# A change to a kernel

A Trainium2 kernel in raw Bass. Each change is traced through the code before it is run; then its result is given, and at the end why.

## The inputs

From the reference program:

~~~python
D_MODEL = 2048
BATCH = 1
SEQ = 256
DEPTH = 1
CTX_LEN = 256
GRID_W = 64
N_MIXERS = 3
MIXER_NA = 0
MIXER_GMLP = 1
MIXER_CONV = 2
NA_HEADS = 16
HEAD_DIM = D_MODEL // NA_HEADS
WIN_H = 8
WIN_W = 16
QROWS = 2
GM_WIDTH = 2 * D_MODEL
GM_GROUPS = 16
GM_GROUP_DIM = GM_WIDTH // GM_GROUPS
GM_CHUNK = 128
FFN_DIM = 5504
N_MOD = 6
EPS = 1e-6
H_A = 8
DQK_A = 128
DV_A = 256
D_A = H_A * DV_A
QK_A = H_A * DQK_A
CHUNK = 64
CONV_K = 4
H_B = 16
D_NOPE = 128
D_ROPE = 64
D_HQK = D_NOPE + D_ROPE
D_VB = 128
D_B = H_B * D_VB
Q_LORA = 512
KV_LORA = 512
Q_BLOCK = 128
ROPE_THETA = 10000.0
NEG_INF = -1e30
SPLIT_SIZES = (QK_A, QK_A, D_A, D_A, H_A, H_A, D_A, Q_LORA, KV_LORA, D_ROPE, D_B, D_MODEL, D_MODEL)
N_IN = sum(SPLIT_SIZES)
_drawn_inputs = setup_inputs
def setup_inputs(seed=0):
    out = dict(first_inputs(seed))
    for name, value in second_inputs(seed + 1).items():
        if name != "x":
            out[name + "_2"] = value
    return out
def setup_inputs(seed=0):
    import zlib
    import numpy as np
    out = dict(_drawn_inputs(seed))
    spreads = {}
    factors = {'norm_mix_g': 8.0,
     'b_ada': 2.739,
     'na_q_g': 8.0,
     'na_k_g': 8.0,
     'na_rpb': 8.0,
     'ffn_conv_b': 8.0,
     'norm_g_2': 8.0,
     'mlstm_norm_g_2': 8.0,
     'q_lat_g_2': 8.0,
     'kv_lat_g_2': 8.0,
     'q_norm_g_2': 8.0,
     'k_norm_g_2': 8.0}
    for name, (base, spread) in spreads.items():
        noise = np.random.default_rng([zlib.crc32(name.encode()), seed]).standard_normal(out[name].shape)
        drawn = base * np.exp(spread * noise) if base else spread * noise
        out[name] = __import__('jax').numpy.asarray(drawn.astype(out[name].dtype))
    for name, factor in factors.items():
        out[name] = (out[name] * factor).astype(out[name].dtype)
    return out
~~~

## The kernel

This version passes the check below. Parts that the changes do not touch are left out, as marked.

~~~python
import numpy as np
import concourse.bass as bass
import concourse.mybir as mybir
F32 = mybir.dt.float32
F32R = mybir.dt.float32r
I32 = mybir.dt.int32
ALU = mybir.AluOpType
ACT = mybir.ActivationFunctionType
AX = mybir.AxisListType.X
T = 256
D = 2048
KC = 16
KB = 1024
NEG = -1.0e30
EPS = 1e-6
ADA_W = 1024
NRAW = 5
FIRST = (156, 160, 164, 168, 186, 195, 199, 203)
NCH = 8
NSPL = 3
NB = 4
TOKENS = ("v", "v2", "mv", "sig", "silu", "out", "mix", "mixb", "wa", "wb", "lat", "qr", "qn", "kn", "wo", "down0",
          "down1", "wout")
TWO_PI = 2 * np.pi
MAGIC = 12582912.0
def turn_parts():
    parts, rem = [], TWO_PI
    for bits in (5, 17):
        parts.append(float(np.round(rem * 2.0 ** bits) / 2.0 ** bits))
        rem -= parts[-1]
    return parts + [float(np.float32(rem))]
TURN = turn_parts()
SECOND = ((("sig", 0), ("sig", 1), ("sig", 2),
# ... lines 34 to 38 left out
UP_PASS = ((0, 22, 0, 22), (22, 43, 22, 21))
class Waits:
    def __init__(self, engine):
        self.engine, self.seen = engine, {}
    def wait_ge(self, sem, val):
        if val > self.seen.get(id(sem), 0):
            self.seen[id(sem)] = val
            self.engine.wait_ge(sem, val)
class Chain:
    def __init__(self, sem):
        self.sem, self.n = sem, 0
    def up(self):
        self.n += 1
        return 1
def mat_tiles(w, segs, k0=0, nk=KC):
    width = sum(s[1] for s in segs)
    step = max(1, 1024 // width)
    return [("mat", w, k, min(step, k0 + nk - k), segs) for k in range(k0, k0 + nk, step)]
def chunk_tiles(c):
    return [("chunk", "w_ada", k, 2, [(256 * c, 256), (D + 256 * c, 256)]) for k in range(0, KC, 2)]
def ada_tiles(col):
    return [("ada", "w_ada", k, 1, [(col, ADA_W)]) for k in range(KC)]
def weave(a, b):
    out, n = [], 0
    for i, t in enumerate(a):
        out.append(t)
        while n < len(b) and n * len(a) < (i + 1) * len(b):
            out.append(b[n])
            n += 1
    return out
def products():
    out = []
    def add(name, g, w, segs, k0=0, nk=KC):
        out.append((name, g, k0, nk, mat_tiles(w, segs, k0, nk)))
# ... lines 73 to 112 left out
    def __init__(self, kind, n, p=-1, k=0, m=0, c=0, opens=False, closes=False, first=False, last=False):
        self.kind, self.n, self.p, self.k, self.m, self.c = kind, n, p, k, m, c
        self.opens, self.closes, self.first, self.last = opens, closes, first, last
class Program:
# ... lines 117 to 146 left out
        self.landed, count, before = [], [0] * slots, [None] * slots
# ... lines 148 to 182 left out
    def idle(self, name, n):
        for i in range(n):
            self.at[name, i, 0] = len(self.steps)
            self.steps.append(Step("idle", len(self.steps)))
    def early(self, c):
        for half in range(2):
            self.at["early", c, half] = len(self.steps)
            self.steps.append(Step("early", c, k=half))
    def done(self, name, g):
        p = self.of[name, g]
        return self.tile0[p] + len(self.prods[p][4])
    def put(self, where, plus, job, key, phase, uses=0):
        self.side[self.at[where] + plus].append((job, key, phase, uses))
    def count(self):
        n, u = {}, 0
        for pieces in self.side:
            for job, key, phase, uses in pieces:
                if (job, phase) not in n:
                    n[job, phase] = 0
                self.order[job, key, phase] = n[job, phase]
                n[job, phase] += 1
                if uses:
                    self.use[job, key, phase] = u
                    u += uses
def schedule():
    P = Program()
# ... lines 209 to 248 left out
        after = ("q", g + 1, 0) if g < 7 else ("wo", 0, 0)
# ... lines 250 to 271 left out
    def turned(name, g, at, plus):
        P.put(at, plus, "turned", (name, g), 0, 1)
        P.put(at, plus + 1, "turned", (name, g), 1)
    def residual(name, nxt, plus, norm):
        for g in range(4):
            at, n = ((name, g + 1, 0), plus) if g < 3 else (nxt, 0 if norm else plus)
            P.put(at, n, "res", (name, g), 0)
            if norm:
                P.put(at, n, "square", (norm, g), 0)
                if g == 2:
                    P.put(at, n + 3, "presum", norm, 0)
    def normed(z, at, nxt):
        P.put(at, 0, "warm", z, 0)
        P.put(at, 0, "norm", z, 0)
        for i in range(3):
            P.put(at, 0, "scale", (z, i), 0)
        for i, n in enumerate((-1, -1, -1, 0, 2, 4, 6, 8)):
            where, plus = (at, 0) if n < 0 else (nxt, n)
            P.put(where, plus, "turned", ("x" + z, i), 0, 2 if i == 0 else 1)
            P.put(where, plus, "turned", ("x" + z, i), 1)
            if i < 5:
                P.put(where, plus, "scale", (z, i + 3), 0)
# ... lines 294 to 320 left out
        after = ("mqk", g + 1, 0) if g < 3 else ("sig", 0, 0)
# ... lines 322 to 327 left out
    after = {x: seq[i + 1] for i, x in enumerate(seq[:-1])}
# ... lines 329 to 352 left out
        turned("ha", i, ("mix", 3, 0), min(2 * i, 14))
    for g in range(4):
        P.put(("mixb", g + 1, 0) if g < 3 else ("wa", 0, 0), 0, "mix", ("mixb", g), 0)
    for i in range(8):
        turned("ob", i, ("wa", 0, 0), min(2 * i + 1, 14))
    for g in range(4):
        P.put(("wa", g + 1, 0) if g < 3 else ("wb", 0, 0), 0, "wa_out", g, 0)
    for g in range(4):
        nxt = ("wb", g + 1, 0) if g < 3 else ("wout", 0, 0)
        P.put(nxt, 0, "wb_out", g, 0)
        for i in range(2):
            turned("y", 2 * g + i, nxt, 4 + 2 * i)
        P.put(("wout", g + 1, 0) if g < 3 else ("end", 0, 0), 0, "out", g, 0)
    P.count()
    return P
SEMS = ("energy", "energy_row", "energy_sq", "rx", "early", "v_pe", "v_sum", "ada_sel", "cond", "const", "xload", "cload", "pad", "bias0", "bias1", "convw", "pos", "stored", "silu_c", "hi", "lo", "used",
        "ada_pe", "ada_dv", "ada_row", "side", "side0", "side1", "side2", "side3", "out0", "out1",
        "dve", "act", "pool", "xtload", "gbias", "res", "xsq", "xr", "scaled0", "scaled1", "xf_hi", "xh_hi", "xlo", "sel", "k_r", "k_rh", "k_rl", "q_hi", "k_hi", "k_lo", "mod_t", "mod_hi", "mod_lo", "gain", "scales", "maxed", "exped", "weighed",
        "o_hi", "biased", "masked", "l_mask", "q_sq", "k_sq", "rq",
        "centre", "gated_f", "glu", "u_hi", "conv", "h_hi", "h_lo",
        "rope", "tables", "kr_raw", "kr_tok", "kr_rot", "gate_a", "gate_b", "gate_d", "lat_sq", "lat_r", "lat0_hi",
        "lat1_hi", "m_centre", "m_qk", "m_a", "m_e", "m_den", "m_sq", "m_r", "qr_sq", "q_rope",
        "qn_sq", "kn_sq", "q_tok", "k_tok", "l_max", "l_exp", "l_sum", "gated", "ha_hi", "ob_hi",
        "mv_ones", "grow", "zeros", "y_part", "y", "y_hi", "xo")
def build(nc, I, out):
    P = schedule()
    plan, steps = P.plan, P.steps
    base = 16512
    def at(name, shape, dt, kb):
        return nc.alloc_sbuf_tensor_at(name, shape, dt, offset=base + int(kb * KB))
    S = {n: nc.alloc_semaphore("s_" + n) for n in SEMS}
    s_raw = [nc.alloc_semaphore(f"s_raw{i}") for i in range(NRAW + len(FIRST))]
# ... lines 385 to 388 left out
    X = at("X", [128, KC, T], F32, 44)
    XT = at("XT", [128, 2, D], F32, 44)
    ada_acc = [at(f"ada_acc{i}", [128, ADA_W], F32, 60 + 4 * i) for i in range(2)]
    CSP = at("CSP", [128, KC, 32], F32, 60)
    AR = [at(f"AR{i}", [128, 512], F32, 62 + 2 * i) for i in range(2)]
    used = [68]
    def const(name, shape, dt=F32):
        n = int(np.prod(shape[1:])) * 4
        t = at(name, shape, dt, used[0])
        used[0] += ((n + 31) // 32 * 32) / KB
        assert used[0] <= 74, (name, used[0])
        return t
    ident = const("ident", [128, 128])
    ones = const("ones", [128, 128])
    means = const("means", [128, 7])
    sel = const("sel", [128, 2])
    m2048, m512, m256, m192, m128 = (means[:, n:n + 1] for n in range(5))
    na_mask = const("na_mask", [128, 64])
    caus_q = const("caus_q", [128, 128])
    caus_k = const("caus_k", [128, 128])
    freq = const("freq", [128, 32])
    grows = const("grows", [128, 2, 64])
    MOD = const("MOD", [128, 6, KC])
    MODC = const("MODC", [128, 2, KC])
    bada = const("bada", [128, 6, KC])
    CS = const("CS", [128, 2, KC])
    gmix = const("gmix", [128, KC])
    gffn = const("gffn", [128, KC])
    gqk = const("gqk", [128, 2])
    g2 = const("g2", [128, KC])
    mg = const("mg", [128, KC])
    glat = const("glat", [128, 2, 4])
    gn = const("gn", [128, 2])
# ... lines 422 to 426 left out
    cw2 = const("cw2", [128, 4, 16])
    gb = const("gb", [8, 2])
# ... lines 429 to 431 left out
    RQ = const("RQ", [128, 2, 8])
# ... lines 433 to 439 left out
    CV = const("CV", [128, 3, 8])
# ... lines 441 to 443 left out
    SEL = at("SEL", [128, 4, 128], F32R, 74)
    KV, KY, KA = (at(f"K{n}", [128, T], F32, 44 + i) for i, n in enumerate("VYA"))
    KRL = at("KRL", [128, 2, T], F32R, 47)
    XHL = at("XHL", [128, 2, KC, 512], F32R, 76)
    XC = at("XC", [128, KC, T], F32, 140)
    OHL = at("OHL", [128, 2, KC, T], F32R, 140)
    QH = [at(f"QH{i}", [128, 2, T], F32R, 172 + 10 * i) for i in range(2)]
    QL = [at(f"QL{i}", [128, 2, T], F32R, 49 + 2 * i) for i in range(2)]
    KBf = [at(f"KB{i}", [128, 2, 512], F32, 174 + 10 * i) for i in range(2)]
    KL = [at(f"KL{i}", [128, 2, 512], F32R, 174 + 10 * i) for i in range(2)]
    KH = at("KH", [128, 2, 512], F32R, 53)
    VB = [at(f"VB{i}", [128, 4, T], F32, 178 + 10 * i) for i in range(2)]
    SB = [at(f"SB{i}", [128, 512], F32, 192 + 2 * i) for i in range(2)]
    BH = [at(f"BH{i}", [128, 6, 64], F32, 196 + 1.5 * i) for i in range(2)]
    PT = at("PT", [128, 4, T], F32, 199)
    SQ = [at(f"SQ{i}", [128, 512], F32, 203 + 2 * i) for i in range(2)]
    RX = at("RX", [128, 512], F32, 190)
    RV = [at(f"RV{i}", [128, 512], F32, 180 + 2 * i) for i in range(2)]
    ESQ = [at(f"ESQ{i}", [128, 512], F32, 164 + 2 * i) for i in range(4)]
    NT = [at(f"NT{i}", [128, 4, T], F32, 172 + 4 * i) for i in range(2)]
    MT = [at(f"MT{i}", [128, T], F32, 180 + i) for i in range(6)]
    EV = [at(f"EV{i}", [128, 2, T], F32, kb) for i, kb in enumerate((178, 66, 172, 192))]
    padt = at("padt", [120, 2, 128], F32, 192)
    rpbt = at("rpbt", [120, 2, 31], F32, 194)
    GATE = {"wo": at("G1", [128, D], F32, 108), "down0": at("G2", [128, D], F32, 192)}
    GATE["down1"] = GATE["down0"]
    RTMP = at("RTMP", [128, 2, 512], F32, 182)
    HN = {"f": at("HNF", [128, 2, D], F32, 124), "h": at("HNH", [128, 2, D], F32, 166)}
    MTF = [at(f"MTF{i}", [128, 2, T], F32, 186 + 2 * i) for i in range(2)]
    FHL = at("FHL", [128, KC, 2, T], F32R, 76)
    HID = at("HID", [128, 2, 22, T], F32R, 108)
    fcw = at("fcw", [128, 86, 3], F32, 152)
    fcb = at("fcb", [128, 86], F32, 153.25)
    CA = [at(f"CA{i}", [128, 2, T], F32, 154 + 2 * i) for i in range(2)]
    UP = [at(f"UP{i}", [128, 2, T], F32, 158 + 2 * i) for i in range(2)]
    CE = [at(f"CE{i}", [128, T], F32, 162 + i) for i in range(2)]
    HHL = at("HHL", [128, 2, KC, T], F32R, 76)
    LAT = at("LAT", [128, 2, 2, 4, T], F32R, 108)
    HA = at("HA", [128, 2, D], F32, 124)
    OB = at("OB", [128, 2, D], F32, 140)
    MQK = [at(f"MQK{i}", [128, 4, T], F32, 156 + 4 * i) for i in range(2)]
    MV = [at(f"MV{i}", [128, 2, 2, T + 1], F32, 164 + 5 * i) for i in range(2)]
    LQN = [at(f"LQN{i}", [128, 4, T], F32, 156 + 16 * i) for i in range(2)]
    LKN = [at(f"LKN{i}", [128, 4, T], F32, 160 + 16 * i) for i in range(2)]
    LV = [at(f"LV{i}", [128, 2, 512], F32, 164 + 16 * i) for i in range(2)]
    LQR = [[at(f"LQR{i}{n}", [128, 2, T], F32, kb) for n, kb in enumerate(kbs)] for i, kbs in enumerate(((168, 74), (184, 205)))]
    LKR = [at(f"LKR{i}", [128, 2, T], F32, 170 + 16 * i) for i in range(2)]
    LTMP = at("LTMP", [128, 2, 512], F32, 174)
    LJUNK = at("LJUNK", [128, 2, 512], F32, 192)
    MA = at("MA", [128, 2, 128], F32, 185)
    ME = at("ME", [128, 384], F32, 186)
    MP = at("MP", [128, 384], F32, 188)
    MSQ = at("MSQ", [128, 2, T], F32, 189.5)
    LS = at("LS", [128, 3, 128], F32, 188)
    LP = at("LP", [128, 3, 128], F32, 189.5)
    QKT = at("QKT", [128, 2, 4, 128], F32, 191)
    QRT = at("QRT", [128, 2, 4, 64], F32, 195)
    QRR = at("QRR", [128, 2, 4, 64], F32, 197)
    RT = at("RT", [128, 2, 4, 64], F32, 199)
    KRH = at("KRH", [128, 2, 4, 64], F32, 201)
    RA, RB = (at(f"R{n}", [128, 2, 2, 64], F32, 203 + i) for i, n in enumerate("AB"))
    KRR, KR1, KR2, KROT = (at(f"KR{n}", [128, 2, 64], F32, kb) for n, kb in zip("R12T", (205, 205.5, 206, 207)))
    KRF = at("KRF", [64, T], F32, 186)
# ... lines 507 to 509 left out
    CSN = [at(f"CSN{i}", [128, 2, 32], F32, 188.5 + i / 2) for i in range(2)]
    GROW = at("GROW", [128, T], F32, 196)
    RG = [at(f"RG{i}", [128, 2, 512], F32, 60 + 4 * i) for i in range(2)]
    VHL = at("VHL", [128, 2, KC, T], F32R, 156)
    WHL = at("WHL", [128, 2, KC, T], F32R, 76)
    GA = at("GA", [128, 2, D], F32, 108)
    GB = at("GB", [128, 2, D], F32, 124)
    PG = [nc.alloc_psum_tensor(f"PG{i}", [128, 2, 512], F32) for i in range(2)]
    PS = [nc.alloc_psum_tensor(f"PS{i}", [128, 512], F32) for i in range(NB)]
    PX = PS[3]
    pad_dram = nc.dram_tensor("pad_rpb", [16 * 15 * 128 + 256], F32)
    def xready(z, k):
        u = use("turned", ("x" + z, k // 2), 0)
        return emptied(u + k) if k < 2 else emptied(u)
    def bank(u):
        return PS[u % NB]
    def use(job, key, phase, more=0):
        return P.use[job, key, phase] + more
    def emptying(u):
        return S[f"side{u % NB}"]
    def free(u):
        return emptying(u), u // NB + (u % NB < 3)
    def full(u):
        return S["side"], u + 1
    def emptied(u):
        return emptying(u), u // NB + 1 + (u % NB < 3)
    def nth(job, key, phase):
        return P.order[job, key, phase] + 1
    def turn(name, g):
        return g if name == "k" and g < 2 else P.of[name, g] + 1
    def out_sem(name, g):
        return S[f"out{turn(name, g) % 2}"]
    def out_done(name, g):
        if name == "v" and g < 2:
            return S["side2"], 1
        return out_sem(name, g), turn(name, g) // 2 + 1
    def result(name, g):
        return PG[turn(name, g) % 2]
    def q_result(g):
        return result("q", g)[:, 0, :]
    def product_done(name, g):
        if name == "k" and g < 2:
            return S["early"], g + 1
        return S["used"], P.done(name, g)
    def v_full(c, j):
        return (S["v_pe"], 3 * c + j + 1) if j < 3 else (S["used"], 2 * c + 2)
    def q_squares(g):
        return ESQ[g] if g < 2 else SQ[0]
    def k_squares(g, j):
        return ESQ[2 + j] if g == 1 else SQ[j]
    def mod_done(z, c):
        return S["mod_lo"], nth("mod", (z, c), 1)
    def gate_cols(name, g):
        return GATE[name][:, 512 * g:512 * g + 512]
    def gate_done(name, g):
        return emptied(use("ada_red", (4 if name == "wo" else 6) + g // 2, 0, g % 2))
    def flat(a):
        return a.rearrange("p a n -> p (a n)")
    def quad(a):
        return a.rearrange("p (a c) n -> p a (c n)", a=2)
    def two(a):
        return a.rearrange("p (a n) -> p a n", a=2)
    def cols4(a, g):
        return a[:, :, 512 * g:512 * g + 512]
# ... lines 574 to 576 left out
    def rev(tile, off, dims):
        return bass.AP(tile, off + 63, dims + [[-1, 64]])
    def raw_of(i):
        t = plan[i]
        return raw[P.slot[i]][:, 0:t[3] * sum(s[1] for s in t[4])]
    def weights(step):
        t = P.prods[step.p][4][step.m - P.tile0[step.p]]
        n = sum(s[1] for s in t[4])
        m = step.m % NSPL
        return (x[m][:, step.c * n:step.c * n + n] for x in (wh, wl))
    def norm_source(z, j):
        return (XC if z == "c" else X)[:, 4 * j:4 * j + 4, :]
    def rx(z):
        return RX[:, T:2 * T] if z == "c" else RX[:, 0:T]
    def mod_to(z, c):
        o = T * (z == "c")
        return XHL[:, 0, c, o:o + T], XHL[:, 1, c, o:o + T]
    def shift(z, c):
        return (MOD if z == "x" else MODC)[:, 0, c:c + 1]
    consts = ((ident, "ident"), (means, "means"), (sel, "sel"), (na_mask, "na_mask"), (caus_q, "caus_q"),
              (caus_k, "caus_k"), (freq, "freq"), (bada, "b_ada"), (gmix, "g_mix"), (gffn, "g_ffn"),
              (gqk, "g_qk"), (g2, "g_in"), (mg, "g_ml"), (glat, "g_lat"), (gn, "g_nope"), (grows, "g_rope"),
              (cw2, "conv2"), (gb, "gate_b"), (rpbt, "rpb"))
    const_done = (S["const"], 16 * len(consts))
    def sync(sp):
        w = Waits(sp)
        sp.dma_start(X[:, :, :], I["xT"].rearrange("(c p) t -> p c t", p=128)).then_inc(S["xload"], 16)
        sp.dma_start(XC[:, :, :], I["ctxT"].rearrange("(c p) t -> p c t", p=128)).then_inc(S["cload"], 16)
        for i, (kind, name, k, nk, segs) in enumerate(plan):
            j = P.slot_before[i]
            if j is not None:
                n = P.index[j]
                if plan[j][0] == "mat":
                    w.wait_ge(S["lo"], n + 1)
                elif plan[j][0] == "chunk":
                    w.wait_ge(S["ada_pe"], n + 1)
                else:
                    w.wait_ge(S["ada_dv"], n + 1)
            width = sum(s[1] for s in segs)
            dst = raw_of(i).rearrange("p (c n) -> p c n", c=nk)
            col = 0
            for n0, wd in segs:
                src = I[name][128 * k:128 * (k + nk), n0:n0 + wd].rearrange("(c p) n -> p c n", p=128)
                sp.dma_start(dst[:, :, col:col + wd], src).then_inc(s_raw[P.slot[i]], 16)
                col += wd
        for g in range(4):
            for j in range(2):
                w.wait_ge(*((S["xo"], g + 1) if j == 0 else out_done("wout", g)))
                sp.dma_start(out[128 * j:128 * j + 128, 512 * g:512 * g + 512],
                             XT[:, j, 512 * g:512 * g + 512]).then_inc(S["stored"], 16)
        w.wait_ge(S["stored"], 16 * 8)
    def gpsimd(po):
        w = Waits(po)
        po.memset(CSP[:, :, :], 0.0).then_inc(S["pool"], 1)
        po.memset(ones[:, :], 1.0).then_inc(S["pool"], 1)
        for dst, src in consts:
            po.dma_start(dst[tuple(slice(None) for _ in dst.shape)], I[src]).then_inc(S["const"], 16)
        po.memset(padt[:, :, :], 0.0).then_inc(S["pool"], 1)
        w.wait_ge(S["pool"], 3)
        w.wait_ge(*const_done)
        po.tensor_copy(padt[:, :, 48:79], rpbt[:, :, :]).then_inc(S["pool"], 1)
        w.wait_ge(S["pool"], 4)
        po.dma_start(pad_dram[0:30720].rearrange("(a p n) -> p a n", a=2, n=128), padt[:, :, :]).then_inc(S["pad"], 16)
        w.wait_ge(S["pad"], 16)
        w.wait_ge(*product_done("early", 0))
        for h in range(16):
            s = h % 2
            if h >= 2:
                w.wait_ge(S["biased"], 2 * (h - 1))
            for half in range(2):
                src = bass.AP(pad_dram, (h * 15 + 5 - half) * 128, [[1, 64], [128, 6], [1, 64]])
                po.dma_start(BH[s][64 * half:64 * half + 64, :, :], src).then_inc(S[f"bias{s}"], 16)
            w.wait_ge(S[f"bias{s}"], 32 * (h // 2 + 1))
            po.tensor_tensor(BH[s][:, :, :], BH[s][:, :, :], na_mask[:, :].unsqueeze(1).to_broadcast([128, 6, 64]),
                             ALU.add).then_inc(S["masked"], 1)
        w.wait_ge(*product_done("v", 7))
        po.dma_start(GATE["wo"][:, :], I["b_gate"][0:1, :].to_broadcast([128, D])).then_inc(S["gbias"], 16)
        w.wait_ge(*product_done("wo", 0))
        po.dma_start(XT[:, :, :], I["x"].rearrange("(j p) d -> p j d", p=128)).then_inc(S["xtload"], 16)
        w.wait_ge(*product_done("wo", 3))
        po.dma_start(GATE["down0"][:, :], I["b_gate"][1:2, :].to_broadcast([128, D])).then_inc(S["gbias"], 16)
        po.dma_start(posi[:, :], I["positions"]).then_inc(S["pos"], 16)
        po.dma_start(fcw[:, :, :], I["ffn_cw"]).then_inc(S["convw"], 16)
        po.dma_start(fcb[:, :], I["ffn_cb"]).then_inc(S["convw"], 16)
        for g in range(43):
            b = g % 2
            w.wait_ge(S["gated_f"], g + 1)
            po.tensor_tensor(CE[b][:, :], CE[b][:, :], CA[b][:, 1, :], ALU.mult).then_inc(S["glu"], 1)
        w.wait_ge(*product_done("small", 0))
        for b in range(2):
            po.memset(MV[b][:, :, :, T:T + 1], 1.0).then_inc(S["mv_ones"], 1)
        po.memset(GROW[:, :], 0.0).then_inc(S["grow"], 1)
        w.wait_ge(*emptied(use("mlstm", 7, 4, 1)))
        w.wait_ge(S["kr_rot"], 1)
        for b in range(2):
            for n in range(2):
                p0 = 64 - 64 * n
                po.memset(LQR[b][n][p0:p0 + 64, :, :], 0.0).then_inc(S["zeros"], 1)
                w.wait_ge(S["zeros"], 2 * b + n + 1)
        for g in range(4):
# ... lines 677 to 684 left out
            w.wait_ge(S["pool"], 5 + g)
            po.tensor_tensor(QRR[:, :, :, :], QRR[:, :, :, :], RT[:, :, :, :], ALU.add).then_inc(S["q_rope"], 1)
    def tensor(pe):
        w = Waits(pe)
        def chunk(n):
            c, t = n // 8, n % 8
            if n == 0:
                w.wait_ge(S["silu_c"], 2)
            if t == 0:
                w.wait_ge(S["ada_row"], c)
# ... lines 695 to 702 left out
            end.then_inc(S["ada_pe"], 1)
        def early(c, half):
            if c == 0:
                w.wait_ge(S["rx"], 1)
            k0, k1 = 2 * c, 2 * c + 1
            k = k1 if half else k0
            w.wait_ge(S["lo"], k + 1)
            w.wait_ge(*mod_done("x", k))
            w.wait_ge(*mod_done("c", k))
            hi, lo = wh[k % NSPL], wl[k % NSPL]
            for j in range(4):
# ... lines 714 to 717 left out
                if k == KC - 1 and j % 2:
                    end.then_inc(S["early"], 1)
            if not half:
                return
            for j in range(4):
                n, dst, cols = 4 * c + j, PS[1 + j % 2], slice(128 * j, 128 * j + 128)
                if n >= 2:
                    w.wait_ge(S["v_sum"], n - 1)
                for k in (k0, k1):
                    hi, lo = (x[k % NSPL][:, 512:1024] for x in (wh, wl))
# ... lines 728 to 730 left out
                if j < 3:
                    end.then_inc(S["v_pe"], 1)
            end.then_inc(S["used"], 2)
        def operands(name, k):
            if name in ("q", "k", "v"):
# ... lines 736 to 764 left out
        def product(step):
# ... lines 766 to 768 left out
            if step.opens:
                w.wait_ge(S["lo"], step.m + 1)
            if step.first:
                w.wait_ge(S[f"out{t % 2}"], t // 2)
# ... lines 773 to 801 left out
            if step.closes:
                end.then_inc(S["used"], 1)
        def piece(job, key, phase):
            u = P.use.get((job, key, phase), 0)
            ps = bank(u)
            if (job, phase) == ("energy", 1):
                z, j = key
                w.wait_ge(S["pool"], 2)
                w.wait_ge(S["energy_sq"], nth("energy", key, 0))
                for ch in range(4):
                    o = T * (z == "c")
                    end = pe.matmul(PS[0][32 * ch:32 * ch + 32, o:o + T], ones[:, 0:32], NT[j % 2][:, ch, :],
                                    start=z == "x" and j == 0, stop=j == 3, skip_group_check=True)
                end.then_inc(S["energy"], 1)
            elif (job, phase) == ("rx", 1):
                w.wait_ge(S["energy_row"], 1)
                pe.matmul(PS[1][:, :], ones[:, :], AR[1][:, :], start=True, stop=True).then_inc(S["energy"], 1)
            elif (job, phase) == ("rows", 1):
                w.wait_ge(*const_done)
                w.wait_ge(S["ada_row"], key + 1)
                w.wait_ge(S["energy_row"], 1)
                if key:
                    w.wait_ge(S["gain"], key)
                for b in range(4):
                    end = pe.matmul(PS[0][:, 2 * b:2 * b + 2], AR[key % 2][:, 128 * b:128 * b + 128], sel[:, :],
                                    start=b == 0, stop=b == 3, skip_group_check=True)
                end.then_inc(S["ada_sel"], 1)
            elif (job, phase) == ("ada_red", 0):
                w.wait_ge(S["ada_dv"], KC * key + KC)
# ... lines 831 to 856 left out
            elif (job, phase) == ("k_mul", 0):
                g, j = key
                w.wait_ge(S["sel"], 1)
                w.wait_ge(S["k_rl"], g + 1)
                w.wait_ge(*free(u))
# ... lines 862 to 866 left out
            elif job == "warm":
                p = P.of["up" if key == "f" else "lat", 0]
                t = p + 1
                m = P.tile0[p]
                w.wait_ge(S["lo"], m + 1)
                w.wait_ge(S[f"out{t % 2}"], t // 2)
                for n in range(28):
# ... lines 874 to 1023 left out
    def scalar(ac):
# ... lines 1025 to 1027 left out
        def split_upto(m):
            while front[0] < len(P.mat_at) and front[0] <= m:
                n = front[0]
                i = P.mat_at[n]
                src = raw_of(i)
                w.wait_ge(s_raw[P.slot[i]], P.landed[i])
                if n >= NSPL:
                    w.wait_ge(S["used"], n - NSPL + 1)
                ac.activation(wh[n % NSPL][:, 0:src.shape[1]], src, ACT.Copy).then_inc(S["hi"], 1)
                front[0] += 1
        def piece(job, key, phase):
# ... lines 1039 to 1041 left out
            elif (job, phase) == ("energy", 0):
                z, j = key
                n = P.order[job, key, 0]
                if n >= 2:
                    w.wait_ge(S["energy"], n - 1)
                w.wait_ge(S["xload" if z == "x" else "cload"], 16)
                ac.activation(NT[n % 2][:, :, :], norm_source(z, j), ACT.Square).then_inc(S["energy_sq"], 1)
            elif (job, phase) == ("rx", 0):
                w.wait_ge(S["energy"], 8)
                ac.activation(AR[1][:, :], PS[0][:, :], ACT.Copy).then_inc(S["energy_row"], 1)
            elif (job, phase) == ("rows", 0):
                w.wait_ge(S["ada_pe"], 8 * key + 8)
                if key >= 1:
                    w.wait_ge(S["ada_sel"], max(key - 1, 1))
                ac.activation(AR[key % 2][:, :], PX[:, :], ACT.Copy).then_inc(S["ada_row"], 1)
            elif job == "square":
# ... lines 1058 to 1068 left out
                              scale=xr[:, 0:1]).then_inc(S["scaled0"], 1)
            elif (job, phase) == ("mod", 0):
                z, ch = key
                n = P.order[job, key, 0]
                w.wait_ge(S["mod_t"], n + 1)
                ac.activation(mod_to(z, ch)[0], MT[n % 6][:, :], ACT.Identity, bias=shift(z, ch)).then_inc(S["mod_hi"], 1)
            elif (job, phase) == ("q_out", 0):
                g, b = key, key % 2
                if g >= 2:
                    w.wait_ge(*full(use("k_sum", g - 1, 0)))
                w.wait_ge(*product_done("q", g))
                ps = q_result(g).rearrange("p (a n) -> p a n", n=64)
                ac.activation(rev(q_squares(g), 0, [[512, 128], [64, 8]]), ps, ACT.Square).then_inc(S["q_sq"], 1)
                if g >= 2:
                    w.wait_ge(*full(use("attn", 2 * g - 3, 0, 1)))
                w.wait_ge(S["scales"], 3)
                ac.activation(rev(QH[b], 0, [[512, 128], [64, 8]]), ps, ACT.Copy, scale=gqk[:, 0:1]).then_inc(S["q_hi"], 1)
            elif (job, phase) == ("k_out", 0):
                g, b = key, key % 2
                w.wait_ge(*product_done("k", g))
                for j in range(2):
                    if g >= 2:
                        w.wait_ge(*full(use("q_out", g, 1)))
                        w.wait_ge(*full(use("k_sum", g - 1, 0)))
                    ac.activation(k_squares(g, j)[:, :], result("k", g)[:, j, :], ACT.Square).then_inc(S["k_sq"], 1)
                if g >= 2:
                    w.wait_ge(*full(use("attn", 2 * g - 3, 0, 1)))
                ac.activation(KBf[b][:, :, :], result("k", g)[:, :, :], ACT.Copy,
                              scale=gqk[:, 1:2]).then_inc(out_sem("k", g), 1)
            elif job == "v_part" and key[0] == 0:
                j = key[1]
                if j == 3:
                    w.wait_ge(S["pad"], 16)
                w.wait_ge(*v_full(0, j))
                ac.activation(flat(EV[j][:, :, :]), PS[1 + j % 2][:, :], ACT.Copy).then_inc(S["v_sum"], 1)
            elif (job, phase) == ("k_mul", 2):
                g, j = key
# ... lines 1106 to 1109 left out
            elif (job, phase) == ("k_sum", 3):
                if key == 0:
                    ac.activation(SEL[:, :, :], ident[:, 0:128:32].unsqueeze(2).to_broadcast([128, 4, 128]),
                                  ACT.Copy).then_inc(S["sel"], 1)
                else:
                    w.wait_ge(*full(use("k_mul", (key - 1, 1), 0)))
# ... lines 1116 to 1155 left out
            elif (job, phase) == ("up_out", 2):
                g, b = key, key % 2
                if g == 0:
                    w.wait_ge(S["convw"], 32)
                if g >= 2:
                    w.wait_ge(S["glu"], g - 1)
# ... lines 1162 to 1165 left out
                                        scale=fcw[:, ch, 1:2])
                end.then_inc(S["centre"], 1)
            elif (job, phase) == ("up_out", 5):
                g, b = key, key % 2
                if g >= 2:
                    w.wait_ge(S["h_lo"], g - 1)
                w.wait_ge(S["conv"], g + 1)
                ac.activation(CE[b][:, :], CA[b][:, 0, :], ACT.Silu).then_inc(S["gated_f"], 1)
            elif (job, phase) == ("up_out", 6):
                g, b = key, key % 2
                if g >= 22:
                    w.wait_ge(*product_done("down0", 3))
                w.wait_ge(S["glu"], g + 1)
                ac.activation(HID[:, 0, g % 22, :], CE[b][:, :], ACT.Copy).then_inc(S["h_hi"], 1)
            elif (job, phase) == ("rope", 0) and key < 2:
                w.wait_ge(S["rope"], 2 * key + 1)
                ac.activation(CSN[key][:, :, :], turn_[:, :, :], ACT.Sin).then_inc(S["rope"], 1)
            elif (job, phase) == ("small", 0):
                w.wait_ge(*product_done("small", 0))
                ac.activation(KRF[:, :], result("small", 0)[0:64, 0, 0:T], ACT.Copy).then_inc(S["kr_raw"], 1)
            elif (job, phase) == ("small", 2):
                u = use("small", 0, 1)
                w.wait_ge(*full(u))
                for n in range(2):
                    ac.activation(KR1[:, n, :], bank(u)[:, 64 * n:64 * n + 64], ACT.Square, accum_out=krs[:, n:n + 1])
                ac.activation(KRR[:, :, :], bank(u)[:, 0:128].rearrange("p (a n) -> p a n", a=2),
                              ACT.Copy).then_inc(emptying(u), 1)
                w.wait_ge(*out_done("small", 0))
                ac.activation(gates[:, 2, :], gates[:, 1, :], ACT.Abs).then_inc(c.sem, c.up())
                w.wait_ge(c.sem, c.n)
                ac.activation(gates[:, 2, :], gates[:, 2, :], ACT.Exp, scale=-1.0).then_inc(S["gate_a"], 1)
            elif (job, phase) == ("small", 5):
                w.wait_ge(S["gate_b"], 1)
                ac.activation(gates[:, 2, :], gates[:, 2, :], ACT.Ln).then_inc(S["gate_a"], 1)
            elif (job, phase) == ("small", 6):
                w.wait_ge(S["gate_b"], 2)
                ac.activation(gates[:, 4, :], gates[:, 4, :], ACT.Exp, scale=-1.0).then_inc(S["gate_a"], 1)
            elif (job, phase) == ("lat", 0):
# ... lines 1204 to 1270 left out
            elif (job, phase) == ("qr_out", 0):
# ... lines 1272 to 1281 left out
                end.then_inc(S["qr_sq"], 1)
                ac.activation(QRT[:, :, :, :], src, ACT.Copy).then_inc(out_sem("qr", g), 1)
            elif (job, phase) in (("qn_out", 0), ("kn_out", 0)):
                g, k_side = key, job == "kn_out"
# ... lines 1286 to 1297 left out
            elif (job, phase) in (("qn_out", 3), ("kn_out", 3)):
# ... lines 1299 to 1302 left out
                for i in range(2):
                    w.wait_ge(*full(u + i))
                    ac.activation((LKN if k_side else LQN)[b][:, 2 * i:2 * i + 2, :], two(bank(u + i)[:, :]), ACT.Copy,
                                  scale=gn[:, int(k_side):int(k_side) + 1]).then_inc(emptying(u + i), 1)
                w.wait_ge(*full(u + 2))
                if k_side:
# ... lines 1309 to 1349 left out
            elif (job, phase) == ("turned", 1):
# ... lines 1351 to 1381 left out
                end.then_inc(S[name + "_hi"], 1)
        ac.dma_start(CS[:, :, :], I["conds"]).then_inc(S["cond"], 16)
        w.wait_ge(S["cond"], 16)
        ac.activation(CSs[:, :, :], CS[:, :, :], ACT.Silu).then_inc(S["silu_c"], 1)
        w.wait_ge(S["pool"], 1)
        ac.activation(CSP[:, :, 0:2], CS[:, :, :].rearrange("p z k -> p k z"), ACT.Silu).then_inc(S["silu_c"], 1)
        for s, step in enumerate(steps):
            if step.kind == "mat" and step.opens:
# ... lines 1390 to 1392 left out
    def vector(dv):
# ... lines 1394 to 1396 left out
        def ada(n):
# ... lines 1398 to 1400 left out
            w.wait_ge(s_raw[P.slot[i]], P.landed[i])
            w.wait_ge(S["silu_c"], 1)
            if k == 0:
                if a >= 2:
                    w.wait_ge(*full(use("ada_red", a - 2, 0, int(a >= 6))))
                else:
                    w.wait_ge(S["ada_sel"], NCH)
                dv.tensor_scalar(acc[:, :], raw_of(i), CSs[:, 0, k:k + 1], None, ALU.mult).then_inc(S["ada_dv"], 1)
            else:
                w.wait_ge(S["ada_dv"], n)
                dv.scalar_tensor_tensor(out=acc[:, :], in0=raw_of(i), scalar=CSs[:, 0, k:k + 1], in1=acc[:, :],
                                        op0=ALU.mult, op1=ALU.add).then_inc(S["ada_dv"], 1)
        def split_upto(m):
            while front[0] < len(plan) and (plan[front[0]][0] != "mat" or P.index[front[0]] <= m):
                i = front[0]
                n = P.index[i]
                if plan[i][0] == "ada":
                    ada(n)
                elif plan[i][0] == "mat":
                    src = raw_of(i)
                    x = src.shape[1]
                    w.wait_ge(S["hi"], n + 1)
                    dv.tensor_tensor(wl[n % NSPL][:, 0:x], src, wh[n % NSPL][:, 0:x], ALU.subtract).then_inc(S["lo"], 1)
                front[0] += 1
        def rsqrt(src, n, eps, sem=None, mean=1, to=None):
            v, y, a = CV[:, 0, 0:n], CV[:, 1, 0:n], CV[:, 2, 0:n]
            w.wait_ge(c.sem, c.n)
            if mean > 1:
                dv.tensor_scalar(v, src, 1.0 / mean, eps, ALU.mult, ALU.add).then_inc(c.sem, c.up())
                w.wait_ge(c.sem, c.n)
                dv.tensor_scalar(v, v, 1.0e38, None, ALU.min).then_inc(c.sem, c.up())
                w.wait_ge(c.sem, c.n)
            elif sem is None:
# ... lines 1434 to 1469 left out
        def piece(job, key, phase):
# ... lines 1471 to 1473 left out
            elif (job, phase) == ("rx", 2):
                v, a = (RV[n][:, :] for n in range(2))
                y = RX[:, :]
                w.wait_ge(S["energy"], 9)
                dv.tensor_scalar(v, PS[1][:, :], 1.0 / (32 * D), EPS, ALU.mult, ALU.add).then_inc(c.sem, c.up())
                w.wait_ge(c.sem, c.n)
                dv.tensor_scalar(v, v, 1.0e38, None, ALU.min).then_inc(c.sem, c.up())
                w.wait_ge(c.sem, c.n)
                dv.tensor_scalar(y.bitcast(I32), v.bitcast(I32), -0.5, 1597463007.0, ALU.mult,
                                 ALU.add).then_inc(c.sem, c.up())
                for n in range(3):
# ... lines 1485 to 1493 left out
                    else:
                        end.then_inc(S["rx"], 1)
            elif (job, phase) == ("rows", 2):
                f = slice(2 * key, 2 * key + 2)
                w.wait_ge(*const_done)
                w.wait_ge(S["ada_sel"], key + 1)
                for z, m in enumerate((MOD, MODC)):
                    for j in range(2):
# ... lines 1502 to 1548 left out
            elif (job, phase) == ("mod", 0):
                z, ch = key
                n = P.order[job, key, 0]
                if n >= 6:
                    w.wait_ge(S["mod_lo"], n - 5)
                w.wait_ge(S["rx"], 1)
                w.wait_ge(S["gain"], ch // 2 + 1)
                src = (XC if z == "c" else X)[:, ch, :]
# ... lines 1557 to 1582 left out
            elif job == "v_part" and key[0]:
                ch, j = key
                n, ps = 4 * ch + j, PS[1 + j % 2]
                w.wait_ge(*v_full(ch, j))
                w.wait_ge(S["v_sum"], 4 * NCH - 3 if (ch, j) == (NCH - 1, 1) else n - 3)
                if ch < NCH - 1:
                    dv.tensor_tensor(flat(EV[j][:, :, :]), ps[:, :], flat(EV[j][:, :, :]), ALU.add).then_inc(S["v_sum"], 1)
                    return
                for b in range(2):
                    end = dv.tensor_tensor(VB[b][:, j, :], ps[:, T * b:T * b + T], EV[j][:, b, :], ALU.add)
                end.then_inc(S["v_sum"] if j < 2 else S[f"side{j - 1}"], 1)
            elif (job, phase) == ("k_sum", 1):
                u = use("k_sum", key, 0)
# ... lines 1596 to 1600 left out
                w.wait_ge(*emptied(u))
                dv.tensor_scalar(v, v, 1.0e38, None, ALU.min).then_inc(c.sem, c.up())
                w.wait_ge(c.sem, c.n)
                dv.tensor_scalar(y.bitcast(I32), v.bitcast(I32), -0.5, 1597463007.0, ALU.mult,
# ... lines 1605 to 1677 left out
                ch, u, dst = g + 43 * z, UP[b][:, z, :], CA[b][:, z, :]
                w.wait_ge(S["centre"], g + 1)
                w.wait_ge(*out_done("up", g))
                dv.scalar_tensor_tensor(out=dst[:, 1:T], in0=u[:, 0:T - 1], scalar=fcw[:, ch, 0:1], in1=dst[:, 1:T],
                                        op0=ALU.mult, op1=ALU.add).then_inc(c.sem, c.up())
                w.wait_ge(c.sem, c.n)
                end = dv.scalar_tensor_tensor(out=dst[:, 0:T - 1], in0=u[:, 1:T], scalar=fcw[:, ch, 2:3],
                                              in1=dst[:, 0:T - 1], op0=ALU.mult, op1=ALU.add)
                if z == 1:
                    end.then_inc(S["conv"], 1)
            elif (job, phase) == ("up_out", 7):
                g, b = key, key % 2
                w.wait_ge(S["h_hi"], g + 1)
                dv.tensor_tensor(HID[:, 1, g % 22, :], CE[b][:, :], HID[:, 0, g % 22, :], ALU.subtract).then_inc(S["h_lo"], 1)
            elif (job, phase) == ("rope", 0):
                if key == 2:
                    w.wait_ge(S["rope"], 4)
                    cos, sin = (x[:, :, :] for x in CSN)
                    for z in range(2):
                        g = grows[:, z, :]
                        dv.tensor_tensor(RA[:, z, :, :].rearrange("p a (h n) -> p a h n", h=2),
                                         g.rearrange("p (h n) -> p h n", h=2).unsqueeze(1).to_broadcast([128, 2, 2, 32]),
                                         cos.unsqueeze(2).to_broadcast([128, 2, 2, 32]), ALU.mult)
                        dv.scalar_tensor_tensor(out=RB[:, z, :, 0:32], in0=sin, scalar=-1.0,
                                                in1=g[:, 32:64].unsqueeze(1).to_broadcast([128, 2, 32]), op0=ALU.mult,
                                                op1=ALU.mult)
                        end = dv.tensor_tensor(RB[:, z, :, 32:64], sin, g[:, 0:32].unsqueeze(1).to_broadcast([128, 2, 32]),
                                               ALU.mult)
                    end.then_inc(S["tables"], 1)
                    return
                if key == 0:
                    w.wait_ge(S["pos"], 16)
                    dv.tensor_copy(posf[:, :], posi[:, :]).then_inc(c.sem, c.up())
                    w.wait_ge(c.sem, c.n)
# ... lines 1712 to 1720 left out
                w.wait_ge(c.sem, c.n)
                dv.tensor_scalar(whole_, t_, MAGIC, None, ALU.add).then_inc(c.sem, c.up())
                w.wait_ge(c.sem, c.n)
                dv.tensor_scalar(whole_, whole_, -MAGIC, None, ALU.add).then_inc(c.sem, c.up())
                src = ang_
                for part in TURN:
# ... lines 1727 to 1732 left out
                w.wait_ge(c.sem, c.n)
                dv.tensor_scalar(t_, t_, -3.1415925, None, ALU.max).then_inc(S["rope"], 1)
            elif (job, phase) == ("small", 0):
                ps = result("small", 0)
# ... lines 1737 to 1740 left out
            elif (job, phase) == ("small", 2):
# ... lines 1742 to 1748 left out
                G = gates
                w.wait_ge(S["gate_a"], 1)
                dv.tensor_scalar(G[:, 2, :], G[:, 2, :], 1.0, None, ALU.add).then_inc(S["gate_b"], 1)
            elif (job, phase) == ("small", 5):
                G = gates
# ... lines 1754 to 1765 left out
                w.wait_ge(c.sem, c.n)
                dv.tensor_tensor(G[:, 4, :], G[:, 2, :], G[:, 3, :], ALU.add).then_inc(S["gate_b"], 1)
                w.wait_ge(S["gate_b"], 2)
            elif (job, phase) == ("small", 6):
                w.wait_ge(S["gate_a"], 3)
                w.wait_ge(S["grow"], 1)
                dv.tensor_scalar(GROW[0:8, :], gates[:, 3, :], -1.0, None, ALU.mult).then_inc(S["gate_d"], 1)
            elif (job, phase) == ("small", 4):
                u = use("small", 0, 3)
# ... lines 1775 to 1956 left out
                        end.then_inc(out_sem("wb", g), 1)
                        w.wait_ge(*out_done("wb", g))
                    dv.tensor_tensor(ga, gb_, ga, ALU.add).then_inc(S["y"], 1)
            elif job == "out":
                g = key
                w.wait_ge(*product_done("wout", g))
                w.wait_ge(S["res"], 24)
                for j in range(2):
                    x = cols4(XT, g)[:, j, :]
                    end = dv.tensor_tensor(x, result("wout", g)[:, j, :], x, ALU.add)
                    if j == 0:
                        end.then_inc(S["xo"], 1)
                    else:
                        end.then_inc(out_sem("wout", g), 1)
        w.wait_ge(*const_done)
        for g, n in ((gqk[:, 0:1], 128), (gn[:, 0:1], 192), (grows[:, 0, :], 192)):
            dv.tensor_scalar(g, g, n ** -0.5, None, ALU.mult).then_inc(S["scales"], 1)
        for s, step in enumerate(steps):
            if step.kind == "mat" and step.opens:
                split_upto(step.m + 2)
            for job, key, phase, _ in P.side[s]:
                piece(job, key, phase)
    with nc.Block() as block:
        block.tensor(tensor)
        block.scalar(scalar)
        block.vector(vector)
        block.gpsimd(gpsimd)
        block.sync(sync)
def constants():
    c = {"ident": np.eye(128)}
    c["means"] = np.tile(1.0 / np.array([2048, 512, 256, 192, 128, 192, 192]), (128, 1))
    c["sel"] = np.stack([np.arange(128) % 32 == z for z in range(2)], 1)
# ... lines 1989 to 1999 left out
    c["freq"] = np.tile(f, (128, 1))
    return {n: np.ascontiguousarray(v, np.float32) for n, v in c.items()}
def kernel(**inputs):
# ... lines 2003 to 2005 left out
    def cols(v, n):
        return v.reshape(n, 128).T
    arr = {
# ... lines 2009 to 2021 left out
        "g_rope": np.tile(np.stack([a["q_norm_g_2"][0, 128:], a["k_norm_g_2"][0, 128:]]), (128, 1, 1)),
# ... lines 2023 to 2031 left out
    for name, v in arr.items():
        v = np.ascontiguousarray(v)
        arrays[f"in_{name}"] = v
        aps[name] = nc.dram_tensor(f"in_{name}", v.shape, mybir.dt.from_np(v.dtype), kind="ExternalInput").ap()
    out = nc.dram_tensor("out_x", [T, D], F32, kind="ExternalOutput").ap()
# ... lines 2037 to 2040 left out
~~~

## The check

Each version is built for the chip and then run in the instruction-level simulator with its race detector on. The run must end, and the outputs must be finite and agree with the reference within bounds. A version can fail by a data race, a semaphore race, a deadlock, NaN or inf, wrong values, a read of memory that it has not written, or a refusal by the build. The simulator fills memory that was never written with NaN and refuses most reads of bytes that still belong to an earlier tile.

## Change 1, to the kernel above

~~~diff
--- before.py
+++ after.py
@@ -365,7 +365,7 @@
         P.put(("wout", g + 1, 0) if g < 3 else ("end", 0, 0), 0, "out", g, 0)
     P.count()
     return P
-SEMS = ("energy", "energy_row", "energy_sq", "rx", "early", "v_pe", "v_sum", "ada_sel", "cond", "const", "xload", "cload", "pad", "bias0", "bias1", "convw", "pos", "stored", "silu_c", "hi", "lo", "used",
+SEMS = ("energy", "energy_row", "energy_sq", "rx", "early", "v_pe", "v_sum", "ada_sel", "cond", "const", "late_const", "xload", "cload", "pad", "bias0", "bias1", "convw", "pos", "stored", "silu_c", "hi", "lo", "used",
         "ada_pe", "ada_dv", "ada_row", "side", "side0", "side1", "side2", "side3", "out0", "out1",
         "dve", "act", "pool", "xtload", "gbias", "res", "xsq", "xr", "scaled0", "scaled1", "xf_hi", "xh_hi", "xlo", "sel", "k_r", "k_rh", "k_rl", "q_hi", "k_hi", "k_lo", "mod_t", "mod_hi", "mod_lo", "gain", "scales", "maxed", "exped", "weighed",
         "o_hi", "biased", "masked", "l_mask", "q_sq", "k_sq", "rq",
@@ -593,11 +593,13 @@
         return XHL[:, 0, c, o:o + T], XHL[:, 1, c, o:o + T]
     def shift(z, c):
         return (MOD if z == "x" else MODC)[:, 0, c:c + 1]
-    consts = ((ident, "ident"), (means, "means"), (sel, "sel"), (na_mask, "na_mask"), (caus_q, "caus_q"),
-              (caus_k, "caus_k"), (freq, "freq"), (bada, "b_ada"), (gmix, "g_mix"), (gffn, "g_ffn"),
-              (gqk, "g_qk"), (g2, "g_in"), (mg, "g_ml"), (glat, "g_lat"), (gn, "g_nope"), (grows, "g_rope"),
-              (cw2, "conv2"), (gb, "gate_b"), (rpbt, "rpb"))
+    consts = ((ident, "ident"), (means, "means"), (sel, "sel"), (bada, "b_ada"), (gmix, "g_mix"), (gffn, "g_ffn"),
+              (gqk, "g_qk"), (rpbt, "rpb"))
     const_done = (S["const"], 16 * len(consts))
+    late_consts = ((na_mask, "na_mask"), (caus_q, "caus_q"), (caus_k, "caus_k"), (freq, "freq"),
+                   (g2, "g_in"), (mg, "g_ml"), (glat, "g_lat"), (gn, "g_nope"), (grows, "g_rope"), (cw2, "conv2"),
+                   (gb, "gate_b"))
+    late_done = (S["late_const"], 16 * len(late_consts))
     def sync(sp):
         w = Waits(sp)
         sp.dma_start(X[:, :, :], I["xT"].rearrange("(c p) t -> p c t", p=128)).then_inc(S["xload"], 16)
@@ -638,6 +640,10 @@
         w.wait_ge(S["pool"], 4)
         po.dma_start(pad_dram[0:30720].rearrange("(a p n) -> p a n", a=2, n=128), padt[:, :, :]).then_inc(S["pad"], 16)
         w.wait_ge(S["pad"], 16)
+        w.wait_ge(S["lo"], 8)
+        for dst, src in late_consts:
+            po.dma_start(dst[tuple(slice(None) for _ in dst.shape)], I[src]).then_inc(S["late_const"], 16)
+        w.wait_ge(*late_done)
         w.wait_ge(*product_done("early", 0))
         for h in range(16):
             s = h % 2
@@ -1081,7 +1087,7 @@
                 ac.activation(rev(q_squares(g), 0, [[512, 128], [64, 8]]), ps, ACT.Square).then_inc(S["q_sq"], 1)
                 if g >= 2:
                     w.wait_ge(*full(use("attn", 2 * g - 3, 0, 1)))
-                w.wait_ge(S["scales"], 3)
+                w.wait_ge(S["scales"], 1)
                 ac.activation(rev(QH[b], 0, [[512, 128], [64, 8]]), ps, ACT.Copy, scale=gqk[:, 0:1]).then_inc(S["q_hi"], 1)
             elif (job, phase) == ("k_out", 0):
                 g, b = key, key % 2
@@ -1178,6 +1184,8 @@
                 w.wait_ge(S["glu"], g + 1)
                 ac.activation(HID[:, 0, g % 22, :], CE[b][:, :], ACT.Copy).then_inc(S["h_hi"], 1)
             elif (job, phase) == ("rope", 0) and key < 2:
+                w.wait_ge(*late_done)
+                w.wait_ge(S["scales"], 3)
                 w.wait_ge(S["rope"], 2 * key + 1)
                 ac.activation(CSN[key][:, :, :], turn_[:, :, :], ACT.Sin).then_inc(S["rope"], 1)
             elif (job, phase) == ("small", 0):
@@ -1690,7 +1698,12 @@
                 w.wait_ge(S["h_hi"], g + 1)
                 dv.tensor_tensor(HID[:, 1, g % 22, :], CE[b][:, :], HID[:, 0, g % 22, :], ALU.subtract).then_inc(S["h_lo"], 1)
             elif (job, phase) == ("rope", 0):
+                if key == 0:
+                    w.wait_ge(*late_done)
+                    for g in (gn[:, 0:1], grows[:, 0, :]):
+                        dv.tensor_scalar(g, g, 192 ** -0.5, None, ALU.mult).then_inc(S["scales"], 1)
                 if key == 2:
+                    w.wait_ge(S["scales"], 3)
                     w.wait_ge(S["rope"], 4)
                     cos, sin = (x[:, :, :] for x in CSN)
                     for z in range(2):
@@ -1969,8 +1982,7 @@
                     else:
                         end.then_inc(out_sem("wout", g), 1)
         w.wait_ge(*const_done)
-        for g, n in ((gqk[:, 0:1], 128), (gn[:, 0:1], 192), (grows[:, 0, :], 192)):
-            dv.tensor_scalar(g, g, n ** -0.5, None, ALU.mult).then_inc(S["scales"], 1)
+        dv.tensor_scalar(gqk[:, 0:1], gqk[:, 0:1], 128 ** -0.5, None, ALU.mult).then_inc(S["scales"], 1)
         for s, step in enumerate(steps):
             if step.kind == "mat" and step.opens:
                 split_upto(step.m + 2)
~~~

### Trace

Step 1, hunks in order.
- `SEMS` gains `"late_const"`, one more semaphore.
- `consts` shrinks to eight (ident, means, sel, bada, gmix, gffn, gqk, rpbt). `late_consts` holds eleven, with `late_done = (S["late_const"], 176)`.
- gpsimd, after the `pad` wait: waits `lo` 8, issues eleven DMAs, waits `late_done`.
- scalar `q_out`: the `scales` wait drops from 3 to 1.
- scalar `rope` 0 and 1: adds waits on `late_done` and `scales` 3.
- vector `rope` 0: waits `late_done` and scales `gn` and `grows`. Key 2 waits `scales` 3.
- vector start: only `gqk` is scaled.

Step 2, counts. The old list had 19 entries. 8 + 11 = 19, and no name is lost or doubled: na_mask, caus_q, caus_k, freq, g2, mg, glat, gn, grows, cw2 and gb are in the late list. `const_done` is computed from the list as 16·8 = 128, and eight DMAs each add 16. `late_done` is 16·11 = 176 from eleven DMAs. Both waits ask for the full total. The Trainium skill's DMA page warns that an intermediate value of a semaphore shared by several DMAs says nothing about which data has landed; a wait for the whole sum does not meet that problem.

Step 3, does the new gpsimd wait deadlock? The line is `w.wait_ge(S["lo"], 8)`. `lo` is raised by the vector's `split_upto`, once for each mat tile. The next gpsimd wait was and still is `product_done("early", 0)`, a value of `used`. On the tensor engine, `early(c, half)` has `k = k1 if half else k0` and `w.wait_ge(S["lo"], k + 1)`: for c = 0 it asks for 1 and 2, for c = 3 for 7 and 8, for c = 7 for 15 and 16. The `early` product completes over k = 0..15, so `lo` 16 precedes it and `lo` 8 is a weaker condition. What remains is whether anything before `lo` 8 needs a gpsimd action now placed behind that wait. Pool work needed early is `pool` 1 and 2 (memsets), `const` and `pad`, all issued before the new line. The scalar's `v_part` (0, 3) waits `S["pad"], 16`, which precedes it too. `masked`, `bias0/1`, `gbias`, `xtload`, `pos` and `convw` were already behind the `early` wait. How early steps trigger the splits lies in left-out lines, but the printed tensor waits require those increments. No cycle.

Step 4, early readers of the moved tables. `rows` 1 on the tensor engine uses `sel` after `const_done`; `rows` 2 on the vector waits `const_done`, and its unseen body fills `MOD`/`MODC` and the gain, for which b_ada and g_mix remain early. `SEL` is made from `ident`, early. The padded bias copy reads `rpbt`, early, after `const_done`. `rsqrt` and `rx` use immediates in the printed parts. `k_out` uses `gqk[:, 1:2]`, early. No printed line of the first mixer reads a moved table other than `na_mask`.

Step 5, `na_mask`. The reader is gpsimd's `po.tensor_tensor(BH[s]..., na_mask...)` for h = 0..15. `w.wait_ge(*late_done)` stands on the same engine before the loop, so h = 0, 8 and 15 all come after all eleven transfers have landed. This one is closed by a direct wait.

Step 6, the second mixer's tables read by engines that did not wait: g2, mg, glat, caus_q, caus_k, cw2, gb. Could a read race with the DMA write, for instance `g2` in a `turned` phase before the scalar reaches `rope`? The chain runs: the late DMAs raise `late_const`; gpsimd waits 176; only then does it issue the BH additions raising `masked`, and later the loads raising `gbias`, `xtload`, `pos` and `convw`. The scalar's `up_out` 2 has `w.wait_ge(S["convw"], 32)` at g = 0, and those DMAs are issued by gpsimd after `late_done`. The scalar is therefore ordered behind all late data by the feed-forward block. The vector waits `S["centre"]`, raised by the scalar after that, and at `rope` 0 waits `late_done` itself. The tensor engine needs `h_hi` and `h_lo` results for the down products, so it is behind as well. The second mixer comes after the down residual. Each read is ordered transitively.

Step 7, the `scales` semaphore. The vector raises it once for `gqk[:, 0:1]`, after `const_done`. The scalar's `wait_ge(S["scales"], 1)` needs exactly that write, and `QH` is scaled by `gqk[:, 0:1]`. Could one of the other two increments satisfy it instead? They are issued in `rope` 0, far behind on the same vector queue, which the Trainium skill calls strict FIFO. They also follow the vector's `late_done` wait. The first increment is always the gqk one. The value is still 128 ** -0.5.

Step 8, scaling in `rope`. At key 0 the loop runs twice: `gn[:, 0:1]`, then `grows[:, 0, :]`, both by 192 ** -0.5 as before, giving `scales` 2 and 3. At key 1 it does not run, so nothing is scaled twice. At key 2 the vector waits `scales` 3 before `g = grows[:, z, :]`, closing the same-engine read after write that the skill says the DRAIN does not protect. In-place fp32 tensor_scalar on SBUF with identical input and output is the form that stood at the start.

Step 9, `gn` on the scalar: `scale=gn[:, ...]` in `qn_out`/`kn_out` 3. The scalar waits `scales` 3 in `rope` 0. The rope placement is in left-out lines, but the rotated queries need the tables of `rope` 2, so gn's scaling should come earlier. The scalar's waits come before its `rope` wait: the vector's key 0 gives `scales` 3 before the `rope` 1 increment, without needing scalar work. No cycle.

Step 10, memory under the late DMAs. They write the const area, 68 to 74 KiB. Printed neighbours are `EV[1]` at 66 + 2 = 68, `AR` to 66, `ada_acc` and `RG` to 68, and `SEL` and one `LQR` at 74. None reaches in, so nothing in use at `lo` 8 is overwritten. Allocation is unchanged.

Step 11, weighing. The riskiest access is the second mixer's read of g2 and others by the scalar; `w.wait_ge(S["convw"], 32)`, whose DMAs come after gpsimd's `late_done`, closes it. The remaining doubt is an unseen early reader of a moved table. A pass is forecast.

Verdict before the run: it passes the check (chance of passing: 88 in 100).

### Result

The version passed the check.

## Why change 1 passed

A near version deadlocked:

~~~text
DeadlockException: Deadlock detected!
simulate(): machine quiescent with 13 timeline(s) still parked — deadlock:
  Core 0: DVE waits for ACT, ACT waits for PL, PL waits for DVE.
  Core 0: DVE is stuck at I-18711 (TensorTensor, kernel.py:1430): s_hi (Sem120) is 2 and must be >= 3. ACT I-14908 (Activation, kernel.py:1041) would add 1, but comes 2 instructions after I-14905, where ACT is stuck; 751 more instructions would add to it.
  Core 0: ACT is stuck at I-14905 (EventSemaphore, just before kernel.py:1108): s_pad (Sem113) is 0 and must be >= 16. PL I-23611 (DMACopy, kernel.py:644) would add 16, but comes 14 instructions after I-23595, where PL is stuck.
[cut]
~~~

From that version to this one:

~~~diff
--- before.py
+++ after.py
@@ -595,7 +595,7 @@
         return (MOD if z == "x" else MODC)[:, 0, c:c + 1]
     consts = ((ident, "ident"), (means, "means"), (sel, "sel"), (bada, "b_ada"), (gmix, "g_mix"), (gffn, "g_ffn"),
-              (gqk, "g_qk"))
+              (gqk, "g_qk"), (rpbt, "rpb"))
     const_done = (S["const"], 16 * len(consts))
-    late_consts = ((rpbt, "rpb"), (na_mask, "na_mask"), (caus_q, "caus_q"), (caus_k, "caus_k"), (freq, "freq"),
+    late_consts = ((na_mask, "na_mask"), (caus_q, "caus_q"), (caus_k, "caus_k"), (freq, "freq"),
                    (g2, "g_in"), (mg, "g_ml"), (glat, "g_lat"), (gn, "g_nope"), (grows, "g_rope"), (cw2, "conv2"),
                    (gb, "gate_b"))
@@ -635,13 +635,14 @@
             po.dma_start(dst[tuple(slice(None) for _ in dst.shape)], I[src]).then_inc(S["const"], 16)
         po.memset(padt[:, :, :], 0.0).then_inc(S["pool"], 1)
-        w.wait_ge(S["lo"], 8)
-        for dst, src in late_consts:
-            po.dma_start(dst[tuple(slice(None) for _ in dst.shape)], I[src]).then_inc(S["late_const"], 16)
         w.wait_ge(S["pool"], 3)
-        w.wait_ge(*late_done)
+        w.wait_ge(*const_done)
         po.tensor_copy(padt[:, :, 48:79], rpbt[:, :, :]).then_inc(S["pool"], 1)
         w.wait_ge(S["pool"], 4)
         po.dma_start(pad_dram[0:30720].rearrange("(a p n) -> p a n", a=2, n=128), padt[:, :, :]).then_inc(S["pad"], 16)
         w.wait_ge(S["pad"], 16)
+        w.wait_ge(S["lo"], 8)
+        for dst, src in late_consts:
+            po.dma_start(dst[tuple(slice(None) for _ in dst.shape)], I[src]).then_inc(S["late_const"], 16)
+        w.wait_ge(*late_done)
         w.wait_ge(*product_done("early", 0))
         for h in range(16):
~~~

The riskiest place is the gpsimd order around `w.wait_ge(S["lo"], 8)`. The scalar's `v_part` (0, 3) runs `w.wait_ge(S["pad"], 16)`, and on that same queue come the `wh` copies that raise `hi`. The vector's split waits `S["hi"], n + 1` before raising `lo`. A pad store queued behind `lo` 8 therefore closes a ring.

The near version did that: `lo` 8 stood before the tensor_copy into `padt` and the `pad_dram` DMA, with `rpbt` among the late tables. Its message shows ACT stuck at `s_pad`, 0 of 16, DVE stuck with `s_hi` at 2 of 3, and the pad DMA, PL I-23611, 14 instructions after I-23595, where PL is stuck. With the third `hi` missing, `lo` can be at most 2. The cut text does not show PL's wait; it is likely the `lo` 8 line, since the message says PL waits for DVE.

Here `rpbt` is early, so `w.wait_ge(*const_done)` covers it. The pad DMA is issued and awaited before `lo` 8, and nothing printed ahead of that store waits on the vector. The later late-table reads follow `late_done` directly, or through `convw` and `centre`.

The rule, from the code and the message: an increment must not queue behind a wait that needs it.

On a chip. No chip run of this version is shown, and a pass in the simulator leaves that open.

The trace in hindsight. Step 3 decided it: it asked whether anything before `lo` 8 needs gpsimd work placed behind that wait, named the scalar's `S["pad"], 16` in `v_part` (0, 3), and noted that the pad store precedes the new line. It did not follow the ring through `hi`, which the near run shows. Its numbers recount: 2c + half + 1 gives 1, 2, then 7, 8, then 15, 16; step 2 gives 16·8 = 128 and 16·11 = 176.

Step 3 left the placing of the splits to left-out lines, step 6 the operands and readers of the second mixer, and step 9 the placing of `rope`. The pass settles, for the simulator only, the doubt about an unseen early reader.

To carry over. When DMA loads are put off behind a wait on another engine's progress, list every increment still queued behind that wait on the issuing engine, and check that none of them is needed, through any chain of engines, to reach the awaited value.
